# A change to a kernel

A Trainium2 kernel in Tile. Each change is traced through the code before it is run; then its result is given, and at the end why.

## The inputs

From the reference program:

~~~python
D_MODEL = 2048
BATCH = 1
SEQ = 256
DEPTH = 2
GRID_W = 64
CTX_LEN = 256
HEAD_DIM = 128
H_A = 4
WIN_H = 8
WIN_W = 16
H_B = 8
KV_B = 2
H_C = 4
DC = HEAD_DIM // 2
Q_BLOCK = 128
ROPE_THETA = 10000.0
EPS = 1e-6
A_W = H_A * HEAD_DIM
B_QW = H_B * HEAD_DIM
B_KW = KV_B * HEAD_DIM
C_W = H_C * HEAD_DIM
GATE_W = 3 * D_MODEL
SPLITS = (A_W, A_W, A_W, A_W, B_QW, B_KW, B_KW, B_QW, C_W, C_W, C_W, C_W, GATE_W)
N_IN = sum(SPLITS)
kernel_name = "hybrid_natten_gqa_diffattn_prefix_dit"
_drawn_inputs = setup_inputs
def setup_inputs(seed: int = 0) -> dict:
    key = jax.random.key(seed)
    ks = jax.random.split(key, 24)
    f32 = jnp.float32
    sd = D_MODEL ** -0.5
    def nrm(k, shape, s):
        return jax.random.normal(k, shape, f32) * s
    return {
        "x": nrm(ks[0], (BATCH, SEQ, D_MODEL), 1.0),
        "c": nrm(ks[1], (BATCH, D_MODEL), 1.0),
        "ctx": nrm(ks[2], (BATCH, CTX_LEN, D_MODEL), 1.0),
        "c_ctx": nrm(ks[3], (D_MODEL,), 1.0),
        "norm_w": 1.0 + nrm(ks[4], (DEPTH, D_MODEL), 0.02),
        "w_ada": nrm(ks[5], (DEPTH, D_MODEL, 3 * D_MODEL), 0.5 * sd),
        "b_ada": nrm(ks[6], (DEPTH, 3 * D_MODEL), 0.01),
        "w_in": nrm(ks[7], (DEPTH, D_MODEL, N_IN), sd),
        "b_gate": nrm(ks[8], (DEPTH, GATE_W), 0.01),
        "rpb": nrm(ks[9], (DEPTH, H_A, 2 * WIN_H - 1, 2 * WIN_W - 1), 0.02),
        "q_norm_w": 1.0 + nrm(ks[10], (DEPTH, HEAD_DIM), 0.02),
        "k_norm_w": 1.0 + nrm(ks[11], (DEPTH, HEAD_DIM), 0.02),
        "lam_q1": nrm(ks[12], (DEPTH, DC), 0.1),
        "lam_k1": nrm(ks[13], (DEPTH, DC), 0.1),
        "lam_q2": nrm(ks[14], (DEPTH, DC), 0.1),
        "lam_k2": nrm(ks[15], (DEPTH, DC), 0.1),
        "subln_w": 1.0 + nrm(ks[16], (DEPTH, HEAD_DIM), 0.02),
        "w_bo_a": nrm(ks[17], (DEPTH, A_W, D_MODEL), A_W ** -0.5),
        "w_bo_b": nrm(ks[18], (DEPTH, B_QW, D_MODEL), B_QW ** -0.5),
        "w_bo_c": nrm(ks[19], (DEPTH, C_W, D_MODEL), C_W ** -0.5),
        "w_out": nrm(ks[20], (DEPTH, D_MODEL, D_MODEL), sd),
        "final_norm_w": 1.0 + nrm(ks[21], (D_MODEL,), 0.02),
    }
def setup_inputs(seed=0):
    import zlib
    import numpy as np
    out = dict(_drawn_inputs(seed))
    spreads = {}
    factors = {'norm_w': 8.0,
     'b_ada': 8.0,
     'b_gate': 8.0,
     'rpb': 8.0,
     'q_norm_w': 8.0,
     'k_norm_w': 8.0,
     'lam_q1': 7.184,
     'lam_k1': 5.605,
     'lam_q2': 6.353,
     'lam_k2': 8.0,
     'subln_w': 8.0,
     'final_norm_w': 2.763}
    for name, (base, spread) in spreads.items():
        noise = np.random.default_rng([zlib.crc32(name.encode()), seed]).standard_normal(out[name].shape)
        drawn = base * np.exp(spread * noise) if base else spread * noise
        out[name] = __import__('jax').numpy.asarray(drawn.astype(out[name].dtype))
    for name, factor in factors.items():
        out[name] = (out[name] * factor).astype(out[name].dtype)
    return out
~~~

## The kernel

This version passes the check below. Parts that the changes do not touch are left out, as marked.

~~~python
import math
import numpy as np
import concourse.bacc as bacc
import concourse.bass as bass
import concourse.tile as tile
from concourse import mybir
from concourse.bass_utils import run_bass_kernel_spmd
from concourse.masks import make_identity
F32 = mybir.dt.float32
F32R = mybir.dt.float32r
AF = mybir.ActivationFunctionType
ALU = mybir.AluOpType
AX = mybir.AxisListType
P = 128
D = 2048
KT = D // P
T = 512
LAT = 256
DEPTH = 2
EPS = 1e-6
NEG = -1e30
GRID = 64
WIN_W = 16
AQ, AK, AV, AZ = 0, 512, 1024, 1536
BQ, BK, BV, BZ = 2048, 3072, 3328, 3584
CQ, CK, CV, CZ = 4608, 5120, 5632, 6144
GA, GB, GC = 6656, 8704, 10752
# ... lines 28 to 51 left out
JOBS = job_columns()
JOB_INDEX = {key: n for n, key in enumerate(JOBS)}
PARAM_COLS = {}
for _name, _width in (("norm_w", 16), ("b_ada", 48), ("b_gate", 48), ("q_norm", 1), ("k_norm", 1), ("subln", 1), ("final", 16)):
    PARAM_COLS[_name] = (sum(w for _, w in PARAM_COLS.values()), _width)
N_PARAM = sum(w for _, w in PARAM_COLS.values())
# ... lines 58 to 61 left out
    def table(n):
        inv = np.float32(10000.0) ** (-np.arange(n, dtype=np.float32) / np.float32(n))
        ang = np.concatenate([row[:, None] * inv, col[:, None] * inv], axis=-1).astype(np.float32)
        return np.cos(ang).T.astype(np.float32), np.sin(ang).T.astype(np.float32)
# ... lines 66 to 73 left out
def window_mask():
    c = np.arange(GRID)
    start = np.clip(c - WIN_W // 2, 0, GRID - WIN_W)
    inside = (c[None] >= start[:, None]) & (c[None] < start[:, None] + WIN_W)
    m = np.where(inside, 0.0, NEG).astype(np.float32)
    return np.concatenate([m, m])
def pair_sum_selector():
    sel = np.zeros((P, 2), np.float32)
    for j in range(4):
        sel[32 * j, 0] = 1.0
        sel[32 * j + 1, 1] = 1.0
    return sel
class Stream:
    def __init__(self, free):
        self.clock = 0.0
        self.threads = []
        self.free = dict(free)
    def spawn(self, gen, delay=0.0):
        self.threads.append([self.clock + delay, None, gen])
    def ready(self, th):
        return th[1] is None or th[1]()
    def resume(self, th):
        try:
            got = next(th[2])
        except StopIteration:
            self.threads.remove(th)
            return
        delay, cond = got if isinstance(got, tuple) else (got, None)
        th[0], th[1] = self.clock + delay, cond
    def tick(self):
        for th in list(self.threads):
            if th[0] <= self.clock and self.ready(th):
                self.resume(th)
    def force(self, cond):
        while not cond():
            ready = [th for th in self.threads if self.ready(th)]
            assert ready, ("no thread can go on", self.free, [(t[2].__qualname__, t[2].gi_frame.f_lineno) for t in self.threads])
            th = min(ready, key=lambda t: t[0])
            self.clock = max(self.clock, th[0])
            self.resume(th)
    def need(self, **n):
        fits = lambda: all(self.free[k] >= v for k, v in n.items())
        while not fits():
            yield 0.0, fits
        self.take(**n)
    def take(self, **n):
        for k, v in n.items():
            self.free[k] -= v
            assert self.free[k] >= 0, k
    def give(self, **n):
        for k, v in n.items():
            self.free[k] += v
    def main_need(self, **n):
        self.force(lambda: all(self.free[k] >= v for k, v in n.items()))
        self.take(**n)
BUFS = {"v": 6, "qk": 6, "pt": 3, "p": 4, "n": 3, "e": 3}
BANKS = {"acc": 4, "s": 2, "t": 1, "o": 1}
AHEAD = 2
class Trunk:
    def __init__(self, tc, ins, out):
        self.tc, self.nc, self.i, self.out = tc, tc.nc, ins, out
        self.st = Stream({**BUFS, **BANKS, "x": 17, "norm": 1, "heads": 2})
    def open_pools(self, stack):
        tc = self.tc
        self.hp = stack.enter_context(tc.tile_pool(name="h", bufs=16))
        self.xp = stack.enter_context(tc.tile_pool(name="x", bufs=17))
        self.wp = stack.enter_context(tc.tile_pool(name="w", bufs=3))
        self.ap = stack.enter_context(tc.tile_pool(name="a", bufs=6))
        self.cp = stack.enter_context(tc.tile_pool(name="c", bufs=1))
        self.ps = stack.enter_context(tc.tile_pool(name="ps", bufs=1, space=bass.MemoryType.PSUM))
        self.dr = stack.enter_context(tc.tile_pool(name="dr", bufs=1, space=bass.MemoryType.DRAM))
        stack.enter_context(tc.manual_schedule())
    def buf(self, tag, name, shape=(P, T), dtype=F32):
        t = self.ap.tile(list(shape), dtype, tag=tag, bufs=BUFS[tag], name=name)
        return t
    def xt(self, name, dtype=F32):
        t = self.xp.tile([P, T], dtype, tag="x", name=name)
        return t
    def ht(self, name):
        t = self.hp.tile([P, 2, T], F32R, tag="h", name=name)
        return t
    def bank(self, name, tag="acc"):
        t = self.ps.tile([P, T], F32, tag=tag, bufs=BANKS[tag], name=name)
        return t
    def columns(self):
        t = self.ap.tile([P, 2], F32, tag="mz", bufs=6, name="mz")
        return t
    def split(self, hi, lo, src):
        self.nc.scalar.copy(hi, src)
        self.nc.vector.tensor_tensor(out=lo, in0=src, in1=hi.bitcast(F32), op=ALU.subtract)
    def mm(self, out, lhsT, rhs, start, stop):
        self.nc.tensor.matmul(out, lhsT=lhsT, rhs=rhs, start=start, stop=stop)
        n = rhs.shape[-1]
        if rhs.dtype == F32R:
            self.st.clock += max(213, 0.422 * n)
            if n == 256:
                self.st.clock -= 104
        else:
            self.st.clock += max(218, 1.68 * n)
    def mm3(self, out, lh, ll, rh, rl, start, stop):
        self.mm(out, lh, rh, start, False)
        self.mm(out, lh, rl, False, False)
        self.mm(out, ll, rh, False, stop)
    def load_block(self, c):
        c.raw = self.wp.tile(list(c.shape), F32, tag="raw", bufs=3, name="raw")
        self.nc.sync.dma_start(out=c.raw, in_=c.src)
        if c.pre is not None:
            c.pre()
    def split_high(self, c):
        c.wh = self.wp.tile(list(c.shape), F32R, tag="wh", bufs=AHEAD + 1, name="wh")
        self.nc.scalar.copy(c.wh, c.raw)
    def split_low(self, c):
        c.wl = self.wp.tile(list(c.shape), F32R, tag="wl", bufs=AHEAD + 1, name="wl")
        self.nc.vector.tensor_tensor(out=c.wl, in0=c.raw, in1=c.wh.bitcast(F32), op=ALU.subtract)
    def stream(self, blocks):
# ... lines 189 to 191 left out
        def upto(what, count):
            while done[what] < min(count, n):
                c = blocks[done[what]]
                done[what] += 1
                if what == "load":
                    self.load_block(c)
                elif what == "high":
                    upto("load", done[what])
                    self.split_high(c)
                else:
                    upto("high", done[what])
                    self.split_low(c)
        def cut(count):
            upto("low", count)
            upto("load", count + 2)
        self.cut, self.cut_load = cut, lambda count: upto("load", count)
        self.start()
        for at, c in enumerate(blocks):
            upto("low", at + 1)
            for step, _ in enumerate(c.body(c.wh, c.wl)):
                if not c.wave:
                    if step == 1:
                        upto("high", at + AHEAD + 1)
                    elif step == 4:
                        upto("low", at + AHEAD + 1)
                        upto("load", at + AHEAD + 4)
                st.tick()
        st.force(lambda: not st.threads)
    def constants(self):
        nc = self.nc
        c = self.cp
        self.ident = c.tile([P, P], F32, name="ident")
        make_identity(nc, self.ident)
        self.ones = c.tile([P, P], F32, name="ones")
        nc.gpsimd.memset(self.ones, 1.0 / P)
        self.eps = c.tile([P, 1], F32, name="eps")
        nc.gpsimd.memset(self.eps, EPS)
        self.rope = c.tile([P, 4, LAT], F32, name="rope")
        self.mask = c.tile([P, GRID], F32, name="mask")
        self.sel = c.tile([P, 2], F32, name="sel")
        self.par = [c.tile([P, N_PARAM], F32, name=f"par{l}") for l in range(DEPTH)]
        self.one_b = c.tile([P, KT], F32, name="one_b")
        self.g = [c.tile([P, KT, 2], F32, name=f"g{l}") for l in range(DEPTH)]
        self.s = [c.tile([P, KT, 2], F32, name=f"s{l}") for l in range(DEPTH)]
        self.gate = [c.tile([P, KT, 2], F32, name=f"gate{l}") for l in range(DEPTH)]
        self.lam = [c.tile([P, 1], F32, name=f"lam{l}") for l in range(DEPTH)]
        self.part = c.tile([P, 64, 2, 2], F32, name="part")
    def par_col(self, l, name, n=0):
        at, _ = PARAM_COLS[name]
        return self.par[l][:, at + n : at + n + 1]
    def par_cols(self, l, name, a, b):
        at, _ = PARAM_COLS[name]
        return self.par[l][:, at + a : at + b]
    def scale_cols(self, l, name, f):
        cols = self.par_cols(l, name, 0, PARAM_COLS[name][1])
        self.nc.vector.tensor_scalar(out=cols, in0=cols, scalar1=f, scalar2=None, op0=ALU.mult)
    @staticmethod
    def lam_init(l):
        return 0.8 - 0.6 * math.exp(-0.3 * l)
    def late_constants(self):
        nc = self.nc
        nc.sync.dma_start(out=self.rope, in_=self.i["rope"])
        nc.sync.dma_start(out=self.mask, in_=self.i["mask"])
        nc.sync.dma_start(out=self.par[1], in_=self.i["params"][1])
        lvs = []
        for l in range(DEPTH):
            yield 4000.0
            lv = self.buf("p", f"lv{l}", (P, 4, 64))
            lvs.append(lv)
            for j, n in enumerate(("lam_q1", "lam_k1", "lam_q2", "lam_k2")):
                nc.sync.dma_start(out=lv[:, j, :], in_=self.i[n][l : l + 1, :].to_broadcast([P, 64]))
        for l, lv in enumerate(lvs):
            yield 8000.0
            self.scale_cols(l, "b_gate", 0.5)
            self.scale_cols(l, "q_norm", P**-0.5)
            self.scale_cols(l, "k_norm", -0.5)
            self.scale_cols(l, "subln", -0.25 * (1.0 - self.lam_init(l)))
            dots = self.cp.tile([P, 2], F32, name=f"ldot{l}")
            junk = self.buf("n", f"lj{l}", (P, 64))
            for j in range(2):
                nc.vector.scalar_tensor_tensor(out=junk, in0=lv[:, 2 * j, :], scalar=1.0, in1=lv[:, 2 * j + 1, :], op0=ALU.mult, op1=ALU.mult, accum_out=dots[:, j : j + 1])
            yield 3000.0
            ex = self.cp.tile([P, 2], F32, name=f"lexp{l}")
            nc.scalar.activation(ex, dots, AF.Exp)
            yield 3000.0
            nc.vector.tensor_tensor(out=self.lam[l], in0=ex[:, 0:1], in1=ex[:, 1:2], op=ALU.subtract)
            nc.vector.tensor_scalar(out=self.lam[l], in0=self.lam[l], scalar1=self.lam_init(l), scalar2=None, op0=ALU.add)
    def silu(self, out, x, th):
        nc = self.nc
        nc.scalar.activation(th, x, AF.Tanh, scale=0.5)
        nc.vector.tensor_scalar(out=th, in0=th, scalar1=0.5, scalar2=0.5, op0=ALU.mult, op1=ALU.add)
        nc.vector.tensor_tensor(out=out, in0=x, in1=th, op=ALU.mult)
    def silu_rows(self, vecs):
        nc = self.nc
        rows = {}
        for v in vecs:
            for half in range(2):
                r = rows[v, half] = self.buf("v", f"row{v}{half}", (P, 1024))
                nc.sync.dma_start(out=r, in_=self.i[("c_ctx", "c")[v]][0:1, 1024 * half : 1024 * half + 1024].to_broadcast([P, 1024]))
                yield 3000.0
        for r in rows.values():
            th = self.buf("qk", "rowt", (P, 1024))
            nc.scalar.activation(th, r, AF.Tanh, scale=0.5)
            yield 3000.0
            nc.vector.tensor_scalar(out=th, in0=th, scalar1=0.5, scalar2=0.5, op0=ALU.mult, op1=ALU.add)
            nc.vector.tensor_tensor(out=r, in0=r, in1=th, op=ALU.mult)
        return rows
    def ada_load(self, l, f, half):
        w = self.buf("qk", "wad", (P, 1024))
        self.nc.sync.dma_start(out=w, in_=self.i["w_ada_t"][l, f, half])
        return w
    def ada_dot(self, part, w, half, rows, vecs):
        for n, v in enumerate(vecs):
            junk = w if n == len(vecs) - 1 else self.buf("v", "junk", (P, 1024))
            self.nc.vector.scalar_tensor_tensor(out=junk, in0=w, scalar=1.0, in1=rows[v, half], op0=ALU.mult, op1=ALU.mult, accum_out=part[:, v, half : half + 1])
    def inv_rms_act(self, ms, r, u):
        nc = self.nc
        nc.scalar.activation(u, ms, AF.Ln, bias=self.eps)
        nc.scalar.activation(r, u, AF.Exp, scale=-0.5)
        nc.scalar.activation(u, r, AF.Square)
    def inv_rms_newton(self, ms, r, u):
        nc = self.nc
        nc.vector.scalar_tensor_tensor(out=u, in0=ms, scalar=self.eps, in1=u, op0=ALU.add, op1=ALU.mult)
        nc.vector.scalar_tensor_tensor(out=r, in0=u, scalar=-3.0, in1=r, op0=ALU.add, op1=ALU.mult)
    def inv_sqrt_small(self, r, v):
        nc = self.nc
        u = self.ap.tile([P, r.shape[-1]], F32, tag="ru", bufs=2, name="ru")
        I32 = mybir.dt.int32
        nc.vector.tensor_scalar(out=u.bitcast(I32), in0=v.bitcast(I32), scalar1=1, scalar2=None, op0=ALU.logical_shift_right)
        nc.vector.tensor_scalar(out=r.bitcast(I32), in0=u.bitcast(I32), scalar1=-1, scalar2=0x5F3759DF, op0=ALU.mult, op1=ALU.add)
        for _ in range(3):
            nc.vector.scalar_tensor_tensor(out=u, in0=r, scalar=-0.5, in1=r, op0=ALU.mult, op1=ALU.mult)
            nc.vector.tensor_tensor(out=u, in0=u, in1=v, op=ALU.mult)
            nc.vector.scalar_tensor_tensor(out=r, in0=u, scalar=1.5, in1=r, op0=ALU.add, op1=ALU.mult)
    def token_rstd(self, sums, tokens, name):
        return self.token_rows(self.token_columns(sums, tokens), tokens, name)
    def token_columns(self, sums, tokens):
        nc = self.nc
        ms = self.bank("ms", "o")
        for t in tokens:
            self.mm(ms[:, t : t + 1], sums[:, P * t : P * t + P], self.ones[:, 0:1], True, True)
        n = slice(tokens[0], tokens[-1] + 1)
        v = self.ap.tile([P, 4], F32, tag="rv", bufs=2, name="rv")
        r = self.ap.tile([P, 4], F32, tag="rs", bufs=4, name="rs")
        nc.vector.tensor_scalar(out=v[:, n], in0=ms[:, n], scalar1=self.eps, scalar2=None, op0=ALU.add)
        self.inv_sqrt_small(r[:, n], v[:, n])
        return r
    def token_rows(self, r, tokens, name):
        nc = self.nc
        row = self.bank("row", "o")
        for t in tokens:
            self.mm(row[:, P * t : P * t + P], r[:, t : t + 1].to_broadcast([P, P]), self.ident, True, True)
        rstd = self.buf("n", name)
        cs = slice(P * tokens[0], P * tokens[-1] + P)
        nc.scalar.copy(rstd[:, cs], row[:, cs])
        return rstd
    def scale_x(self, kt, rstd):
        x = self.xs[kt]
        self.nc.vector.tensor_tensor(out=x, in0=x, in1=rstd, op=ALU.mult)
    def modulate(self, l, kt):
        nc = self.nc
        x = self.xs[kt]
        h = self.ht(f"h{l}_{kt}")
        hf = self.buf("e", "hf")
        for grp in range(2):
            cs = slice(LAT * grp, LAT * grp + LAT)
            nc.scalar.activation(hf[:, cs], x[:, cs], AF.Identity, bias=self.s[l][:, kt, grp : grp + 1], scale=self.g[l][:, kt, grp : grp + 1])
        nc.scalar.copy(h[:, 0, :], hf)
        self.h[kt], self.hf[kt] = h, hf
    def modulate_low(self, kt):
        h = self.h[kt]
        self.nc.vector.tensor_tensor(out=h[:, 1, :], in0=self.hf[kt], in1=h[:, 0, :].bitcast(F32), op=ALU.subtract)
    def start(self):
        nc = self.nc
        cc = self.buf("e", "cc", (P, KT, 2))
        nc.sync.dma_start(out=cc, in_=self.i["c_cols"])
        self.xs = []
        for kt in range(KT):
            x = self.xt(f"x0_{kt}")
            nc.sync.dma_start(out=x, in_=self.i["x_t"][kt])
            self.xs.append(x)
            if kt == 3:
                nc.sync.dma_start(out=self.sel, in_=self.i["sel"])
                nc.sync.dma_start(out=self.par[0], in_=self.i["params"][0])
        self.sil = self.buf("p", "sil", (P, KT, 32))
        nc.gpsimd.memset(self.sil, 0.0)
        cth = self.buf("e", "cth", (P, KT, 2))
        self.silu(self.sil[:, :, 0:2], cc, cth)
        self.wss = []
        self.mod_at = 0
        for _ in range(4):
            self.load_mod()
        self.cut_load(1)
        for _ in range(4):
            self.load_mod()
        sums = self.buf("n", "sums")
        nc.scalar.activation(sums, self.xs[0], AF.Square, scale=1.0 / math.sqrt(KT))
        for kt in range(1, KT):
            sq = self.buf("e", "sq")
            nc.scalar.activation(sq, self.xs[kt], AF.Square, scale=1.0 / math.sqrt(KT))
            nc.vector.tensor_tensor(out=sums, in0=sums, in1=sq, op=ALU.add)
        nc.vector.tensor_scalar(out=self.one_b, in0=self.par_cols(0, "b_ada", KT, 2 * KT), scalar1=1.0, scalar2=None, op0=ALU.add)
        for q in range(2):
            self.ada_rows(0, q)
        r = self.token_columns(sums, range(4))
        for q in range(2, 4):
            self.ada_rows(0, q)
        self.rstd = self.token_rows(r, range(4), "rstd0")
        self.ada_cols(0)
        self.scale_x(0, self.rstd)
        self.modulate(0, 0)
        for q in range(4):
            self.ada_rows(1, q)
        self.scale_x(1, self.rstd)
        self.modulate_low(0)
    def load_mod(self):
        if self.mod_at < 4 * KT:
            kt, q = divmod(self.mod_at, 4)
            w = self.buf("qk" if self.mod_at % 2 else "v", "wss", (P, 4, 2 * P))
            self.nc.sync.dma_start(out=w, in_=self.i["w_mod"][kt, q])
            self.wss.append(w)
            self.mod_at += 1
    def ada_rows(self, kt, q):
        if kt >= KT:
            return
        if q == 0:
            self.rows = self.bank(f"ada{kt}", "t")
        w = self.wss.pop(0)
        for j in range(4):
            self.mm(self.rows[32 * j : 32 * j + 32, : 2 * P], self.sil[:, 4 * q + j, :], w[:, j, :], q == 0, q == 3)
        if q == 3:
            self.rowsb = self.buf("p", "rowsb", (P, 2 * P))
            self.nc.scalar.copy(self.rowsb, self.rows[:, : 2 * P])
    def ada_cols(self, kt):
        nc = self.nc
        col = self.bank(f"adac{kt}", "t")
        for j in range(2):
            self.mm(col[:, 2 * j : 2 * j + 2], self.rowsb[:, P * j : P * j + P], self.sel, True, True)
        nc.vector.tensor_scalar(out=self.g[0][:, kt, :], in0=col[:, 0:2], scalar1=self.one_b[:, kt : kt + 1], scalar2=self.par_col(0, "norm_w", kt), op0=ALU.add, op1=ALU.mult)
        nc.vector.tensor_scalar(out=self.s[0][:, kt, :], in0=col[:, 2:4], scalar1=self.par_col(0, "b_ada", kt), scalar2=None, op0=ALU.add)
    def wave_blocks(self, l):
        src = self.i["w_first"][l]
        st = self.st
        qs = slice(0, T) if l == 0 else slice(LAT, T)
        every = slice(0, T)
        def rows(kt, j, wh, wl):
            h, first, last = self.h[kt], kt == 0, kt == KT - 1
            cs = qs if j == 4 else every
            c = slice(512 + P * (j - 4), 512 + P * (j - 3))
            self.mm3(self.wave[j][:, cs], wh[:, c], wl[:, c], h[:, 0, cs], h[:, 1, cs], first, last)
        def values(kt, tt, wh, wl):
            h, first, last = self.h[kt], kt == 0, kt == KT - 1
            t = slice(P * tt, P * tt + P)
            self.mm3(self.wave[tt], h[:, 0, t], h[:, 1, t], wh[:, 0:512], wl[:, 0:512], first, last)
        def between(kt, step):
            if l == 0:
                if step == 1 and kt + 1 < KT:
                    self.ada_cols(kt + 1)
                    self.modulate(0, kt + 1)
                elif step == 2:
                    if kt + 1 < KT:
                        self.modulate_low(kt + 1)
                    if kt + 2 < KT:
                        self.scale_x(kt + 2, self.rstd)
                    self.cut(kt + 3)
                if step >= 3 and kt + 2 < KT:
                    self.ada_rows(kt + 2, step - 3)
                    self.load_mod()
            else:
                if step == 0 and kt + 2 < KT:
                    self.modulate(1, kt + 2)
                elif step == 1 and kt + 3 < KT:
                    self.scale_x(kt + 3, self.rstd)
                elif step == 2 and kt + 2 < KT:
                    self.modulate_low(kt + 2)
                elif step == 3:
                    self.cut(kt + 3)
        def body(kt):
            def go(wh, wl):
                if kt == 0:
                    st.main_need(acc=4, s=2, o=1)
                    self.wave = [self.bank(f"wave{l}_{n}", tag) for n, tag in enumerate(("acc",) * 4 + ("s", "s", "o"))]
                    if l == 0:
                        for _ in range(4):
                            self.load_mod()
                    else:
                        self.modulate(1, 0)
                        self.scale_x(1, self.rstd)
                        self.modulate_low(0)
                        self.modulate(1, 1)
                        self.scale_x(2, self.rstd)
                        self.modulate_low(1)
                if l == 0 and kt == 4:
                    st.spawn(self.late_constants())
                order = [(rows, 4), (rows, 5), (rows, 6)] + [(values, tt) for tt in range(4)]
                if kt == KT - 1:
                    order = order[3:4] + order[:3] + order[4:]
                for step, (what, j) in enumerate(order):
                    what(kt, j, wh, wl)
                    if kt == KT - 1:
                        self.wave_done(l, what is values, j)
                    between(kt, step)
                    yield
            return go
        blocks = [Block(src[kt], (P, 896), body(kt)) for kt in range(KT)]
        for b in blocks:
            b.wave = True
        return blocks
    def wave_done(self, l, is_value, j):
        st = self.st
        acc = self.wave[j]
        if is_value:
            if j == 0:
                st.take(v=4)
                self.vals["A"] = self.new_values(512)
            v = self.vals["A"]
            v["tiles"].append(self.buf("v", "v", (P, 1, 2, T), F32R))
            st.spawn(self.wave_value(acc, v, j))
        elif j == 4:
            st.take(qk=3)
            self.first_q = self.buf("qk", "aq", (P, 2, T), F32R)
            self.evac_split(acc, self.first_q, (0, T) if l == 0 else (LAT, T), P**-0.5)
            st.give(s=1)
        else:
            k = self.buf("qk", "ak", (P, 2, T), F32R)
            self.evac_split(acc, k, (0, T))
            if j == 5:
                st.give(s=1)
                st.take(e=1)
                self.bias[0] = self.bias_tile(l, 0)
                self.start_head(l, "A", 0, [self.first_q], k, qk=2)
            else:
                st.give(o=1)
                self.first_k = k
    def wave_value(self, acc, v, j):
        self.evac_split(acc, self.value_pair(v, j), (0, T))
        self.st.give(acc=1)
        v["done"] = len(v["tiles"]) == 4
        yield 0.0
    def value_pair(self, v, tt):
        per = 512 // v["width"]
        return v["tiles"][tt // per][:, tt % per]
    def job_blocks(self, key, l, cols, src, rhs, done):
        c0, c1 = cols
        box = {}
        def body(half):
            def go(wh, wl):
                if half == 0:
                    self.st.main_need(acc=1)
                    box["acc"] = self.bank(f"{key[0]}{key[1]}_{l}")
                acc = box["acc"]
                for j in range(8):
                    k = 8 * half + j
                    rh, rl = rhs(k)
                    self.mm3(acc[:, c0:c1], wh[:, j, :], wl[:, j, :], rh[:, c0:c1], rl[:, c0:c1], k == 0, k == KT - 1)
                    if k == KT - 1:
                        self.st.spawn(done(acc))
                    yield
            return go
        return [Block(src[half], (P, 8, P), body(half)) for half in range(2)]
    def in_blocks(self, l, key, cols, done):
        return self.job_blocks(key, l, cols, self.i["w_main"][l, JOB_INDEX[key]], lambda k: (self.h[k][:, 0, :], self.h[k][:, 1, :]), done)
    def v_blocks(self, l, src, nchunk, width):
        kk = KT // nchunk
        box = {}
        def body(n):
            def go(wh, wl):
                if n == 0:
                    self.st.main_need(acc=4)
                    box["accs"] = [self.bank(f"v{l}_{tt}") for tt in range(4)]
                for j in range(kk):
                    k = n * kk + j
                    for tt in range(4):
                        t = slice(P * tt, P * tt + P)
                        self.mm3(box["accs"][tt][:, :width], self.h[k][:, 0, t], self.h[k][:, 1, t], wh[:, j, :], wl[:, j, :], k == 0, k == KT - 1)
                        yield
                if n == nchunk - 1:
                    v = self.new_values(width)
                    self.vals["B" if width == 256 else "C"] = v
                    self.st.spawn(self.v_evac(box["accs"], width, v))
            return go
        return [Block(src[n], (P, kk, width), body(n)) for n in range(nchunk)]
    def evac_split(self, acc, dst, cols, scale=1.0):
        nc = self.nc
        c0, c1 = cols
        hi, lo = dst[:, 0, c0:c1], dst[:, 1, c0:c1]
        nc.scalar.activation(hi, acc[:, c0:c1], AF.Copy, scale=scale)
        nc.vector.scalar_tensor_tensor(out=lo, in0=acc[:, c0:c1], scalar=scale, in1=hi.bitcast(F32), op0=ALU.mult, op1=ALU.subtract)
    def new_values(self, width):
        return {"width": width, "tiles": [], "done": False, "heads": 0}
    def value(self, v, tt, part):
        per = 512 // v["width"]
        return v["tiles"][tt // per][:, tt % per, part, :]
    def v_evac(self, accs, width, v):
        per = 512 // width
        for tt in range(4):
            if tt % per == 0:
                yield from self.st.need(v=1)
                t = self.buf("v", "v", (P, per, 2, width), F32R)
                v["tiles"].append(t)
            self.evac_split(accs[tt], self.value_pair(v, tt), (0, width))
            self.st.give(acc=1)
            yield 500.0
        v["done"] = True
    def v_free(self, v):
        v["heads"] += 1
        if v["heads"] == (8 if v["width"] == 256 else 4):
            self.st.give(v=len(v["tiles"]))
    def rotate(self, x, t, table, half):
        nc = self.nc
        co, si = self.rope[:, table, :], self.rope[:, table + 1, :]
        for a in range(0, P, half):
            b = a + half if (a // half) % 2 == 0 else a - half
            nc.vector.tensor_tensor(out=t[b : b + half], in0=x[a : a + half], in1=si[a : a + half], op=ALU.mult)
        nc.vector.tensor_tensor(out=x, in0=x, in1=co, op=ALU.mult)
        nc.vector.tensor_tensor(out=x, in0=x, in1=t, op=ALU.add)
    def a_key(self, l, h, box):
        def done(acc):
            yield from self.st.need(qk=1)
            box["k"] = self.buf("qk", "ak", (P, 2, T), F32R)
            self.evac_split(acc, box["k"], (0, T))
            self.st.give(acc=1)
        return done
    def a_query(self, l, h, box, cols):
        def done(acc):
            yield from self.st.need(qk=1)
            q = self.buf("qk", "aq", (P, 2, T), F32R)
            self.evac_split(acc, q, cols, P**-0.5)
            self.st.give(acc=1)
            yield from self.st.need(e=1)
            self.bias[h] = self.bias_tile(l, h)
            self.start_head(l, "A", h, [q], box.get("k", self.first_k), qk=2)
        return done
# ... lines 625 to 628 left out
        yield from st.need(norm=1)
# ... lines 630 to 632 left out
        yield from st.need(o=1)
# ... lines 634 to 640 left out
        st.give(o=1)
        x = sq
        nc.vector.scalar_tensor_tensor(out=x[:, c0:c1], in0=acc[:, c0:c1], scalar=self.par_col(l, which), in1=r[:, :n], op0=ALU.mult, op1=ALU.mult)
        st.give(acc=1)
        self.rotate(x[:, LAT:T], u[:, :LAT], 0, 64)
        yield from st.need(qk=1)
        dst = self.buf("qk", name, (P, 2, T), F32R)
        self.split(dst[:, 0, c0:c1], dst[:, 1, c0:c1], x[:, c0:c1])
        st.give(norm=1)
        then(dst)
    def b_rope(self, l, acc, cols, then):
        nc, st = self.nc, self.st
        c0, c1 = cols
        yield from st.need(norm=1)
# ... lines 655 to 658 left out
        st.give(acc=1)
        yield 1600.0
        yield from st.need(o=1)
# ... lines 662 to 666 left out
        rs = self.ap.tile([P, 4], F32, tag="rs", bufs=4, name="rs")
        v = self.ap.tile([P, 4], F32, tag="rv", bufs=2, name="rv")
# ... lines 669 to 672 left out
        st.give(o=1)
        yield from st.need(qk=1)
# ... lines 675 to 678 left out
        st.give(norm=1)
        then(dst, rs)
    def c_rope(self, acc, cols, scale, then):
        c0, c1 = cols
        st = self.st
        yield from st.need(norm=1)
        x = self.buf("n", "cx")
        self.nc.scalar.activation(x[:, c0:c1], acc[:, c0:c1], AF.Copy, scale=scale)
        st.give(acc=1)
        yield 1000.0
        t = self.buf("n", "crot")
        self.rotate(x[:, LAT:T], t[:, :LAT], 2, 32)
        yield from then(x)
        st.give(norm=1)
    def c_key(self, box):
        def then(x):
            yield from self.st.need(qk=1)
            k = self.buf("qk", "ck", (P, 2, T), F32R)
            self.nc.scalar.copy(k[:, 0, :], x)
            yield 700.0
            self.nc.vector.tensor_tensor(out=k[:, 1, :], in0=x, in1=k[:, 0, :].bitcast(F32), op=ALU.subtract)
            box["k"] = k
        return lambda acc: self.c_rope(acc, (0, T), 1.0, then)
    def c_query(self, l, h, box, cols):
        c0, c1 = cols
        def then(x):
            yield from self.st.need(qk=2)
            qs = []
            for m in range(2):
                q = self.buf("qk", f"cq{m}", (P, 2, T), F32R)
                z = slice(64 - 64 * m, 128 - 64 * m)
                a = slice(64 * m, 64 * m + 64)
                self.nc.gpsimd.memset(q[z].bitcast(F32), 0.0)
                self.split(q[a, 0, c0:c1], q[a, 1, c0:c1], x[a, c0:c1])
                qs.append(q)
            self.start_head(l, "C", h, qs, box["k"], qk=3)
        return lambda acc: self.c_rope(acc, cols, 0.125, then)
    def bias_tile(self, l, head):
        nc = self.nc
        rpb = self.i["rpb"]
        b = self.buf("e", f"bias{head}", (P, 2, 4, GRID))
        for t in range(2):
            for rr in range(2):
                at = (l * 4 + head) * GRID * 465 + (7 - (2 * t + rr)) * 31 + 15
                nc.sync.dma_start(out=b[64 * rr : 64 * rr + 64, t], in_=bass.AP(rpb.tensor, rpb.offset + at, [[464, GRID], [31, 4], [1, GRID]]))
        return b
    def mask_bias(self, b):
        for t in range(2):
            self.nc.vector.tensor_tensor(out=b[:, t], in0=b[:, t], in1=self.mask[:, None, :].to_broadcast([P, 4, GRID]), op=ALU.add)
    def start_head(self, l, kind, h, q, k, qk, rs=None):
        n = {"A": h, "B": 4 + h, "C": 12 + h}[kind]
        self.st.spawn(self.attend(l, kind, h, n, q, k, self.vals[kind], qk, rs), 4000.0)
    def attend(self, l, kind, h, n, q, k, v, qk, rs):
        nc, st = self.nc, self.st
        yield from st.need(heads=1, x=1)
# ... lines 734 to 745 left out
        st.give(heads=1, qk=qk)
# ... lines 747 to 751 left out
        yield from st.need(pt=2 if nkt == 4 else 1)
# ... lines 753 to 763 left out
        yield from st.need(o=1)
# ... lines 765 to 768 left out
        st.give(pt=2 if nkt == 4 else 1)
# ... lines 770 to 795 left out
        yield from st.need(s=len(q), p=len(q))
# ... lines 797 to 815 left out
        st.give(s=len(q))
# ... lines 817 to 826 left out
        yield from st.need(t=1)
# ... lines 828 to 831 left out
        st.give(p=len(q))
# ... lines 833 to 838 left out
        st.give(t=1)
# ... lines 840 to 843 left out
        def done(acc):
            yield from st.need(e=1)
            th = self.buf("e", "th")
            nc.scalar.activation(th[:, c0:c1], acc[:, c0:c1], AF.Tanh, bias=self.par_col(l, "b_gate", 16 * j + d), scale=0.5)
            yield 1500.0
            nc.sync.dma_start(out=self.spill[l][d, :, j, c0:c1], in_=th[:, c0:c1])
            st.give(acc=1)
            yield 1000.0
            st.give(e=1)
# ... lines 853 to 855 left out
        yield from st.need(v=5, qk=6)
# ... lines 857 to 859 left out
        for at in range(len(halves)):
# ... lines 861 to 867 left out
        st.give(v=5, qk=6)
        finish()
    def both(self, c):
        return c[:, :, None].to_broadcast([P, KT, 2])
    def dots_first(self):
        nc, p = self.nc, self.part
        nc.vector.tensor_tensor(out=p[:, 0:48, :, 0], in0=p[:, 0:48, :, 0], in1=p[:, 0:48, :, 1], op=ALU.add)
        b0, b1 = self.par_cols(0, "b_ada", 0, 48), self.par_cols(1, "b_ada", 0, 48)
        for l, out, n, b, f in ((0, self.gate[0], 0, b0[:, 32:48], 0.5), (1, self.s[1], 16, b1[:, 0:16], None), (1, self.g[1], 32, b1[:, 16:32], 1.0)):
            nc.vector.tensor_tensor(out=out, in0=p[:, n : n + KT, :, 0], in1=self.both(b), op=ALU.add)
            if f is not None:
                nc.vector.tensor_scalar(out=out, in0=out, scalar1=f, scalar2=None, op0=ALU.mult if l == 0 else ALU.add)
        nc.vector.tensor_tensor(out=self.g[1], in0=self.g[1], in1=self.both(self.par_cols(1, "norm_w", 0, KT)), op=ALU.mult)
    def dots_second(self):
        nc, p, gate = self.nc, self.part, self.gate[1][:, :, 1]
        nc.vector.tensor_tensor(out=p[:, 48:64, 1, 0], in0=p[:, 48:64, 1, 0], in1=p[:, 48:64, 1, 1], op=ALU.add)
        nc.vector.tensor_tensor(out=gate, in0=p[:, 48:64, 1, 0], in1=self.par_cols(1, "b_ada", 32, 48), op=ALU.add)
        nc.vector.tensor_scalar(out=gate, in0=gate, scalar1=0.5, scalar2=None, op0=ALU.mult)
# ... lines 886 to 915 left out
        def pre():
            box["th"] = []
            for j in range(3):
                if j != 1:
                    w = self.buf("qk", "thl", (P, 2, T))
                    nc.sync.dma_start(out=w[:, : 2 - j // 2, c0:c1], in_=self.spill[l][d, :, j : j + 2 - j // 2, c0:c1])
                    box["th"] += [w[:, 0, c0:c1], w[:, 1, c0:c1]]
# ... lines 923 to 958 left out
        def pre():
            xo = self.buf("p", "xo")
            if l == 0:
                nc.sync.dma_start(out=xo, in_=self.i["x_t"][d])
            else:
                nc.sync.dma_start(out=xo[:, LAT:T], in_=self.x1[d])
            box["xo"] = xo
# ... lines 966 to 989 left out
        def rhs(k):
            st.force(lambda: self.y[k] is not None)
            return self.y[k][:, 0, :], self.y[k][:, 1, :]
# ... lines 993 to 995 left out
    def reset(self, l):
        self.o, self.og, self.y, self.pair = [None] * 16, [None] * 16, [None] * 16, [None] * 8
# ... lines 998 to 1002 left out
        def filler(kind):
            for _ in range(fill[kind]):
                blocks.extend(self.gate_blocks(l, *gates.pop(0)))
# ... lines 1006 to 1016 left out
        def b_key(g):
            def then(dst):
                keys[g]["k"] = dst
            return lambda acc: self.norm_rope(l, acc, (0, T), "k_norm", "bk", then)
        def b_query(h):
            def then(dst, rs):
                self.start_head(l, "B", h, [dst], keys[h // 4]["k"], 2 if h % 4 == 3 else 1, rs)
            return lambda acc: self.b_rope(l, acc, qcols, then)
# ... lines 1025 to 1053 left out
    def run(self):
        nc = self.nc
        self.constants()
        self.h, self.hf = [None] * KT, [None] * KT
        self.vals, self.bias = {}, {}
        self.x1 = self.dr.tile([KT, P, LAT], F32, name="x1")
        self.spill = [self.dr.tile([KT, P, 3, T], F32, name=f"spill{l}") for l in range(DEPTH)]
        self.stream(self.layer_blocks(0) + self.layer_blocks(1))
        for kt in range(KT):
            x = self.xs[kt][:, LAT:T]
            nc.vector.tensor_tensor(out=x, in0=x, in1=self.rstd[:, LAT:T], op=ALU.mult)
            nc.sync.dma_start(out=self.out[kt], in_=x)
class Block:
    def __init__(self, src, shape, go, pre=None):
        self.src, self.shape, self.go, self.pre, self.first, self.wave = src, shape, go, pre, None, False
    def body(self, wh, wl):
        if self.first is not None:
            self.first()
        yield from self.go(wh, wl)
# ... lines 1073 to 1088 left out
    def tiles(m):
        return np.ascontiguousarray(m.reshape(DEPTH, 2, 8, P, KT, P).transpose(0, 4, 1, 3, 2, 5))
# ... lines 1091 to 1107 left out
def kernel(**inputs):
# ... lines 1109 to 1111 left out
    ins = {n: nc.dram_tensor(n, v.shape, mybir.dt.from_np(v.dtype), kind="ExternalInput").ap() for n, v in arrays.items()}
    out = nc.dram_tensor("out", (KT, P, LAT), F32, kind="ExternalOutput").ap()
# ... lines 1114 to 1121 left out
~~~

## The check

Each version is built for the chip and then run in the instruction-level simulator with its race detector on. The run must end, and the outputs must be finite and agree with the reference within bounds. A version can fail by a data race, a semaphore race, a deadlock, NaN or inf, wrong values, a read of memory that it has not written, or a refusal by the build. The simulator fills memory that was never written with NaN and refuses most reads of bytes that still belong to an earlier tile. Tile gives a tile its slot at its first write; tiles of one tag take their slots in the order in which the code first writes them, while other ready work may be reordered; a deadlock over slots is found when the kernel is built.

## Change 1, to the kernel above

~~~diff
--- before.py
+++ after.py
@@ -396,8 +396,9 @@
         r = self.token_columns(sums, range(4))
         for q in range(2, 4):
             self.ada_rows(0, q)
+        self.cut(1)
+        self.ada_cols(0)
         self.rstd = self.token_rows(r, range(4), "rstd0")
-        self.ada_cols(0)
         self.scale_x(0, self.rstd)
         self.modulate(0, 0)
         for q in range(4):
~~~

### Trace

1. The single hunk is in `start`. It adds `self.cut(1)` after `ada_rows(0, 2)` and `ada_rows(0, 3)`, which touches tags `raw`, `wh`, `wl` and the sync, scalar and vector queues. It also moves `self.ada_cols(0)` ahead of `self.token_rows(...)`, which touches bank tag `t`, `self.g[0][:, 0, :]` and `self.s[0][:, 0, :]`. No shape, tag size or semaphore is edited.

2. Is `self.cut` defined when `start` runs? `stream` executes `self.cut, self.cut_load = cut, lambda count: ...` directly before `self.start()`, and `start` already calls `self.cut_load(1)`. The name exists. The lines that initialise `done` and `n` are left out, but the same closure already served `cut_load(1)`.

3. By hand, before the new call `done` is load 1, high 0, low 0. `cut(1)` runs `upto("low", 1)`: block 0 is taken and low becomes 1. `upto("high", 1)` makes high 1, then `upto("load", 1)` does nothing. `split_high` writes `wh` from `c.raw`, and `split_low` writes `wl` from `raw` and `wh`. `upto("load", 3)` then issues blocks 1 and 2. The wave blocks carry `pre=None`, so `if c.pre is not None` is skipped.

4. Do three `raw` tiles fit? The pool gives `bufs=3`: blocks 0, 1 and 2 take slots 0, 1 and 2 with no earlier owner, so neither DMA waits for a release. `wh` and `wl` have `AHEAD + 1` = 3 slots and use one each. Space is unchanged, because the slot counts and the largest shape of each tag are the same.

5. What happens in later trips? At `at = 0`, `upto("low", 1)` finds low already 1 and emits nothing, so `c.body(c.wh, c.wl)` reads the attributes set in step 3. In trip kt = 0, step 2 calls `self.cut(3)`: blocks 1 and 2 are split from already issued loads, then loads run to 5. Block 3 reuses the slot of block 0, whose two readers come earlier in the code; block 4 reuses that of block 1, split just before. A middle trip, kt = 7, calls `cut(10)` with low at 9: block 9 is split into the slot of block 6, whose body has ended. The last trip, kt = 15, calls `cut(18)`, the same arguments and state as without the hunk. From kt = 0 step 2 onward the counters match the old ones.

6. Can the earlier work block a queue? The sync queue holds the constants, x, four `load_mod`, raw 0, four more `load_mod`, then raw 1 and 2. Of those `load_mod` calls, mod_at 0 to 7 put four tiles in `v` and four in `qk`, six slots each, so none waits. The scalar copy into `wh` needs only the raw 0 DMA. The four calls in body kt = 0 take `v` and `qk` slots five and six. There is no cycle.

7. Does `ada_cols(0)` have its inputs at the new place? It reads `self.rowsb`, written by `nc.scalar.copy` when q == 3 in the loop just above. It reads `self.sel` and `self.par[0]`, loaded at kt == 3, and `self.one_b`, computed before `ada_rows(0, 0)`. All precede it.

8. Bank `t` has one buffer. The order stays `ada0` (read by the copy to `rowsb`), `adac0` (matmuls into columns 0 to 3, read as 0:2 and 2:4), then `ada1` at `ada_rows(1, 0)`. The two transposing matmuls write disjoint columns with start set, each complete in one instruction, so the Trainium skill's point that the first flag clears bits but not data leaves columns 0 and 1 intact. Nothing unwritten is read.

9. Does crossing `token_rows` disturb anything? It uses bank `o`, the `rs` tile `r` and a fresh `n` tile. `ada_cols` allocates none of these, and `r` sits in one of four `rs` slots with no new `rs` tile between. `ms` was read by the vector add into `v` before `row` takes the `o` bank. The order of `sums`, then `rstd0`, in tag `n` is unchanged.

10. Are the consumers still behind? `scale_x(0)` reads `self.rstd` after `token_rows`; `modulate(0, 0)` reads `g[0]` and `s[0]` after both. Same-engine read after write, such as the vector engine reading what it just wrote, is what the framework's tracked dependencies cover. The matmul total added to `st.clock` is the same and no thread has been spawned yet, so thread timing does not move.

11. Operand rules: no new instruction form appears. The splits are the SBUF fp32 to F32R copy and the subtract that `stream` would have issued later, with the same arithmetic and values.

12. Weighing: the riskiest new access is the early load of raw blocks 1 and 2, closed by `bufs=3` with only block 0 before them. The forecast is a pass, with an issue order that changes only when the work starts.

Verdict before the run: it passes the check (chance of passing: 96 in 100).

### Result

The version passed the check.

## Why change 1 passed

A near version deadlocked:

~~~text
DeadlockException: Deadlock detected!
Tile adac0_271 (needed by I-272, InstMatmult from kernel.py::165) is waiting for a slot of tag 't' of pool 'ps' (bufs=1); all of that tag's slots are held by ada1_259.
Tile raw_344 (needed by I-345, InstDMACopy from kernel.py::179) is waiting for a slot of tag 'raw' (without tag= or offset=, a tile's tag is its name) of pool 'w' (bufs=3); all of that tag's slots are held by raw_255, raw_257, raw_342.
If the tiles on a line above must be live at the same time, raise bufs= for their tag or give some of them another tag.
  line 1116, in kernel: with tile.TileContext(nc) as tc, ExitStack() as stack:
~~~

From that version to this one:

~~~diff
--- before.py
+++ after.py
@@ -398,10 +398,9 @@
             self.ada_rows(0, q)
         self.cut(1)
-        self.ada_rows(1, 0)
+        self.ada_cols(0)
         self.rstd = self.token_rows(r, range(4), "rstd0")
-        self.ada_cols(0)
         self.scale_x(0, self.rstd)
         self.modulate(0, 0)
-        for q in range(1, 4):
+        for q in range(4):
             self.ada_rows(1, q)
         self.scale_x(1, self.rstd)
~~~

The narrow resource is PSUM tag `t`, since `BANKS` gives it one buffer. Each `ada` accumulation holds that bank from its first matmul at q == 0 until `self.nc.scalar.copy(self.rowsb, self.rows[:, : 2 * P])` at q == 3. In this version `self.ada_cols(0)` stands after the q == 3 copy of `ada0` and before `for q in range(4): self.ada_rows(1, q)`. The bank therefore passes from `ada0` to `adac0` to `ada1`, and each one's last reader precedes the next first write.

The near version put `self.ada_rows(1, 0)` ahead of `self.ada_cols(0)`, with q 1 to 3 after it. The copy that frees `ada1` thus stood behind the first write of `adac0`. The message says so: `adac0_271` waits for tag `t`, "held by ada1_259". The rule comes from the message and the code.

The second line of the message, `raw_344` waiting behind `raw_255`, `raw_257` and `raw_342`, is likely the consequence: splits that would release those tiles sit behind the stalled work. `self.cut(1)` stands in both versions, so it is not the cause. In this version three raw tiles fit `bufs=3`, and block 0 is already split.

On a chip. No chip run of this version is shown, and a pass in the simulator leaves that open.

The trace in hindsight. The forecast was right. Step 8 decided it: it names the single `t` buffer and the order `ada0`, `adac0`, `ada1`, which is exactly what the near version broke. Step 7 supports it by placing the `rowsb` copy before `ada_cols(0)`.

Recounted: loads reach 3 after `cut(1)` and 5 after `cut(3)`; block 9 takes the slot of block 6; eight `load_mod` calls give four tiles per tag. Step 2 rests partly on the left-out initialisation of `done` and `n`. The ranking in step 12 puts the raw loads first, while the near run shows bank `t` as the tighter place. The result settles the doubt on slots at the build, and the one on early splitting in the simulator only.

To carry over. When calls that share a one-buffer PSUM tag are reordered, list each tile's first write and last read in code order, and check that an accumulation spread over several calls is evacuated before another tile of that tag is first written.
